# Stack of recurrent, attention, state-space and dilated-attention layers with gated FFNs

A Trainium2 kernel in Tile, and a series of changes to it. Each change is traced through the code, then its result is given.

The kernel runs 512 tokens, with 256 context tokens in the first two mixers, through an HGRN and pooling mixer, softmax attention, a Mamba mixer and dilated attention, with feed-forward phases among them. Projections split weights and activations into float32r high and low parts, and `mm3` adds three matmuls per product into fp32 PSUM banks that stay open across the loop over k. `load_w` streams weights by DMA into the tag `wr`, and ScalarE and VectorE make the split into the tags `wh` and `wl`, three slots each. ScalarE and VectorE evacuate the PSUM tiles that `bank` hands out under one tag, and the residual stream stays in SBUF. Tile derives all semaphores from the tile accesses, and slot waits order the reuse of buffers.

## The inputs

The reference program's inputs, by name, type and shape:

~~~text
x: float32 [1, 512, 1024]
c: float32 [1, 1024]
ctx: float32 [1, 256, 1024]
c_ctx: float32 [1024]
ada_w: float32 [2, 1024, 6144]
ada_b: float32 [2, 6144]
norm_g: float32 [2, 4, 1024]
ab_w_in: float32 [1, 1024, 3072]
ab_w_out: float32 [1, 1024, 1024]
pool_w: float32 [1, 4, 128, 128]
pool_scale: float32 [1, 512]
hg_lower: float32 [2, 2, 512]
hg_onorm_g: float32 [1, 128]
att_w_in: float32 [1, 1024, 1536]
att_w_out: float32 [1, 1024, 1024]
att_qnorm_g: float32 [1, 128]
att_knorm_g: float32 [1, 128]
ffn_w_in: float32 [2, 1024, 5632]
ffn_w_out: float32 [2, 2816, 1024]
a_norm_2: float32 [1, 1024]
ssm_w_in_2: float32 [1, 1024, 6176]
ssm_conv_w_2: float32 [1, 4, 4096]
ssm_conv_b_2: float32 [1, 4096]
ssm_dt_bias_2: float32 [1, 32]
ssm_a_log_2: float32 [1, 32]
ssm_d_2: float32 [1, 32]
ssm_norm_2: float32 [1, 2048]
ssm_w_out_2: float32 [1, 2048, 1024]
kv_norm_2: float32 [1024]
w_kv_2: float32 [1024, 1536]
b_norm_2: float32 [1, 1024]
att_w_q_2: float32 [1, 1024, 3072]
att_w_o_2: float32 [1, 1024, 1024]
ffn_norm_2: float32 [2, 1024]
ffn_w_up_2: float32 [2, 1024, 5632]
ffn_conv_w_2: float32 [2, 3, 5632]
ffn_w_down_2: float32 [2, 2816, 1024]
final_norm_2: float32 [1024]
~~~

## The kernel

This version passes the check below. Parts that the changes do not touch are left out, as marked.

~~~python
import math
from contextlib import ExitStack
import numpy as np
import concourse.bass as bass
import concourse.mybir as mybir
FT = mybir.dt.float32
FR = mybir.dt.float32r
I32 = mybir.dt.int32
U8 = mybir.dt.uint8
BF = mybir.dt.bfloat16
AF = mybir.ActivationFunctionType
OP = mybir.AluOpType
AX = mybir.AxisListType
PSUM = bass.MemoryType.PSUM
P = 128
D = 1024
KT = 8
NH = 4
SEQ = 512
CTX = 256
TOK = SEQ + CTX
HID = 22
EPS = 1e-6
class Params:
    def __init__(self):
        self.off, self.n = {}, 0
    def add(self, name, width):
        self.off[name] = (self.n, width)
        self.n += width
PRM = Params()
# ... lines 31 to 38 left out
def cols(v):
    v = np.asarray(v)
    return np.ascontiguousarray(v.reshape(-1, P).T)
def pack_in(w, order):
    k, n = w.shape
    a = w.reshape(k // P, P, n // P, P).transpose(1, 2, 0, 3)
    return np.ascontiguousarray(a[:, order])
def pack_out(w):
    k, n = w.shape
    return np.ascontiguousarray(w.reshape(k // P, P, n // 512, 512).transpose(1, 2, 0, 3))
def shape_consts():
    c = {}
    i = np.arange(P)
    c["ident"] = np.eye(P, dtype=np.float32)
    lv = np.zeros((P, 8, P), np.float32)
    s, t = i[:, None], i[None, :]
    for n in range(7):
        m = 1 << n
        lv[:, n] = (s // (2 * m) == t // (2 * m)) & (s // m != t // m)
    lv[:, 7] = s == t
    c["levels"] = lv
    iv = np.zeros((P, 4, 2, 8), np.float32)
    for g, w in enumerate((2, 4, 8, 16)):
        h = w // 2
        for t_ in range(h):
            iv[:, g, 0, t_] = np.float32(1.0) / np.float32(t_ + h)
        for e in range(1, h):
            iv[:, g, 1, e] = np.float32(1.0) / np.float32(w - e)
    c["poolinv"] = iv
    t = np.arange(SEQ)
    inv = np.float32(10000.0) ** (-np.arange(32, dtype=np.float32) / np.float32(32))
    g = np.zeros((SEQ, 2, 2, 2, 32), np.float32)
    for half, pos in ((0, t // 64), (1, t % 64)):
        ang = pos.astype(np.float32)[:, None] * inv[None, :]
        for part in range(2):
            g[:, 0, half, part] = np.cos(ang)
            g[:, 1, half, part] = np.sin(ang)
    c["tri"] = (i[:, None] <= i[None, :]).astype(np.float32)
    c["sel64"] = (np.arange(64)[:, None] % 32 == np.arange(32)[None, :]).astype(np.float32)
    neg = np.float32(-1e30)
    q_, s_ = i[:, None], np.arange(2 * P)[None, :]
    rel = q_ + P - s_
# ... lines 81 to 100 left out
    def put(name, a):
        off, w = PRM.off[name]
        a = np.asarray(a).reshape(a.shape[0], -1)
        prm[: a.shape[0], off:off + w] = a
# ... lines 105 to 164 left out
class Body:
    def __init__(self, tc, aps):
        self.tc, self.nc, self.a = tc, tc.nc, aps
        self.es = ExitStack()
    def pool(self, name, bufs=1, es=None, **kw):
        return (es or self.es).enter_context(self.tc.tile_pool(name=name, bufs=bufs, reuse_waits="tile", **kw))
    def setup(self):
        nc = self.nc
        self.cp = self.pool("const")
        self.wp = self.pool("weights")
        self.pses = None
        self.psum()
        cp = self.cp
        self.prm = cp.tile([P, PRM.n], FT, name="prm")
        nc.sync.dma_start(self.prm, self.a["prm"])
        self.ident = cp.tile([P, P], FT, name="ident")
        nc.sync.dma_start(self.ident, self.a["k_ident"])
        self.ones = cp.tile([P, P], FT, name="ones")
        nc.vector.memset(self.ones, 1.0)
        self.mhalf = cp.tile([P, 32], FT, name="mhalf")
        nc.gpsimd.memset(self.mhalf, -0.5)
        self.junk = cp.tile([P, D], BF, name="junk")
        self.junkv = cp.tile([P, D], BF, name="junkv")
    def p(self, name, i=None, n=1):
        off, w = PRM.off[name]
        if i is None:
            return self.prm[:, off:off + w]
        return self.prm[:, off + i:off + i + n]
    def psum(self, **more):
        if self.pses is not None:
            self.pses.close()
        self.pses = ExitStack()
        n = 8 - sum(a * b for a, b in more.values())
        self.ps = self.pool("psum", n, es=self.pses, space=PSUM)
        self.pw = {k: (self.pool("psum" + k, b, es=self.pses, space=PSUM), a) for k, (a, b) in more.items()}
    def wide(self, tag):
        pool, a = self.pw[tag]
        return pool.tile([P, 512 * a], FT, name=tag, tag=tag)
    def bank(self, name="b"):
        return self.ps.tile([P, 512], FT, name=name, tag="s")
    def load_w(self, ap):
        nc = self.nc
        sh = list(ap.shape)
        raw = self.wp.tile(sh, FT, name="wr", tag="wr", bufs=3)
        nc.sync.dma_start(raw, ap)
        h = self.wp.tile(sh, FR, name="wh", tag="wh", bufs=3)
        nc.scalar.activation(h, raw, AF.Copy)
        l = self.wp.tile(sh, FR, name="wl", tag="wl", bufs=3)
        nc.vector.tensor_sub(l, raw, h.bitcast(FT))
        return h, l
    def split(self, h, l, src, scale=None):
        nc = self.nc
        if scale is None:
            nc.scalar.activation(h, src, AF.Copy)
            nc.vector.tensor_sub(l, src, h.bitcast(FT))
        else:
            nc.scalar.activation(h, src, AF.Copy, scale=scale)
            nc.vector.scalar_tensor_tensor(l, src, scale, h.bitcast(FT), op0=OP.mult, op1=OP.subtract)
    def mm3(self, out, wh, wl, xh, xl, first, last):
        mm = self.nc.tensor.matmul
        mm(out, wh, xh, start=first, stop=False)
        mm(out, wh, xl, start=False, stop=False)
        mm(out, wl, xh, start=False, stop=last)
    def rstd(self, ms, n, eps_scale=1.0 / D, eps=EPS):
        g = self.nc.gpsimd
        g.tensor_scalar(ms, ms, eps_scale, eps, op0=OP.mult, op1=OP.add)
        g.tensor_tensor(ms, ms, self.mhalf[:, :n], OP.pow)
    def to_channels(self, pool, xs, G, B, XH, XL, off, more=()):
# ... lines 233 to 235 left out
        for x in xs:
            ms = pool.tile([P, 1], FT, name="ms", tag="ms", bufs=4)
            nc.scalar.activation(self.junk, x, AF.Square, accum_out=ms)
            self.rstd(ms, 1)
            t = pool.tile([P, D], FT, name="xn", tag="xn", bufs=4)
            nc.scalar.activation(t, x, AF.Copy, scale=ms)
            xn.append(t)
        for k in range(KT):
# ... lines 244 to 253 left out
            else:
                t = pool.tile([P, n * P], FT, name="mod", tag="mod", bufs=2)
                nc.scalar.activation(t, src, AF.Identity, bias=B[:, k:k + 1], scale=G[:, k:k + 1])
                self.split(h, l, t)
    def row_bcast(self, pool, col, name):
        nc = self.nc
        dt = pool.tile([P, D], FT, name="diag", tag="diag")
        dg = dt.rearrange("p (a b) -> p a b", a=KT)
        nc.vector.tensor_mul(dg, self.ident[:, None, :].to_broadcast([P, KT, P]),
                             col[:, :, None].to_broadcast([P, KT, P]))
        r = pool.tile([P, D], FT, name=name)
        for hf in range(2):
            b = self.bank("rb")
            nc.tensor.matmul(b, self.ones, dt[:, hf * 512:(hf + 1) * 512], start=True, stop=True)
            nc.scalar.activation(r[:, hf * 512:(hf + 1) * 512], b, AF.Copy)
        return r
    def ada_setup(self):
        nc, cp = self.nc, self.cp
        self.ses = ExitStack()
        self.srow = self.pool("srow", es=self.ses, side="right").tile([P, 2, D], FT, name="srow")
        c = self.a["c"]
        nc.sync.dma_start(self.srow, bass.AP(tensor=c.tensor, offset=c.offset, ap=[[0, P], [D, 2], [1, D]]))
        nc.scalar.activation(self.srow, self.srow, AF.Silu)
        self.mc = {}
        for l in range(2):
            for v in range(2):
                self.mc[l, v] = cp.tile([P, 48], FT, name=f"mc{l}{v}")
    def ada(self, l, part, vecs):
        nc = self.nc
        for j in range(8 * part, 8 * part + 8):
            raw = self.wp.tile([P, D], FT, name="wr", tag="wr", bufs=3)
            nc.sync.dma_start(raw, self.a[f"ada{l}"][:, j])
            for v in vecs:
                nc.vector.scalar_tensor_tensor(self.junkv, raw, 1.0, self.srow[:, v], op0=OP.mult, op1=OP.mult,
                                               accum_out=self.mc[l, v][:, j:j + 1])
        for v in vecs:
            m = self.mc[l, v][:, 8 * part:8 * part + 8]
            nc.vector.tensor_add(m, m, self.p(f"ada_b{l}", 8 * part, 8))
    def mod(self, l, v, part):
        return self.mc[l, v][:, 8 * part:8 * part + 8]
    def gain(self, l, v, part, norm):
        t = self.cp.tile([P, 8], FT, name=f"gain{l}{v}{part}")
        self.nc.vector.scalar_tensor_tensor(t, self.mod(l, v, part), 1.0, self.p(norm), op0=OP.add, op1=OP.mult)
        return t
    def gate_row(self, pool, l, v, part, norm):
        t = self.cp.tile([P, 8], FT, name=f"gate{l}{v}{part}")
        self.nc.vector.tensor_mul(t, self.mod(l, v, part), self.p(norm))
        return self.row_bcast(pool, t, f"grow{l}{v}{part}")
    def in_phase(self, XH, XL, wap, blocks, slices, use):
        for j in blocks:
            wh, wl = self.load_w(wap[:, j])
            for i, (o, n) in enumerate(slices):
                b = self.bank("in")
                for k in range(KT):
                    self.mm3(b[:, :n], wh[:, k], wl[:, k], XH[:, k, o:o + n], XL[:, k, o:o + n], k == 0, k == KT - 1)
                use(j, i, b[:, :n])
    def out_phase(self, pair, wap, nk, tiles, use):
        for hf in range(2):
            acc = [self.bank("acc") for _ in tiles]
            for k0 in range(0, nk, 2):
                wh, wl = self.load_w(wap[:, hf, k0:k0 + 2])
                for k in range(k0, k0 + 2):
                    gh, gl = pair(k)
                    for a, t in zip(acc, tiles):
                        s = slice(t * P, (t + 1) * P)
                        self.mm3(a, gh[:, s], gl[:, s], wh[:, k - k0], wl[:, k - k0], k == 0, k == nk - 1)
            for a, t in zip(acc, tiles):
                use(hf, t, a)
    def residual_norm(self, pool, x_of, row_of):
        nc = self.nc
        st = {}
        def use(hf, t, b):
            if hf == 0:
                y = pool.tile([P, 512], FT, name="y0", tag="y0", bufs=6)
                ms = pool.tile([P, 2], FT, name="yms", tag="yms", bufs=6)
# ... lines 329 to 334 left out
            r = pool.tile([P, 1], FT, name="yr", tag="yr", bufs=6)
# ... lines 336 to 338 left out
            for i, src in ((0, y), (1, b)):
                s = slice(i * 512, (i + 1) * 512)
                tmp = pool.tile([P, 512], FT, name="ytmp", tag="ytmp", bufs=2)
# ... lines 342 to 344 left out
    def x0(self, t):
        return self.ctx[:, t] if t < 2 else self.x[:, t - 2]
    def layer0_mixer(self):
        nc, tc = self.nc, self.tc
        SL = ((0, CTX), (CTX, SEQ))
# ... lines 350 to 353 left out
        MX = mp.tile([P, KT, TOK], FT, name="MX")
        with ExitStack() as es1:
            xt = self.pool("xt0", es=es1)
            XH = xt.tile([P, KT, TOK], FR, name="XH")
            XL = xt.tile([P, KT, TOK], FR, name="XL")
            with self.tc.tile_pool(name="nrm0", bufs=1, reuse_waits="tile") as np_:
                xin = np_.tile([P, 6, D], FT, name="xin")
                nc.sync.dma_start(xin[:, :2], self.a["ctx"])
                nc.sync.dma_start(xin[:, 2:], self.a["x"])
                for v, o, n in ((1, 0, 2), (0, 2, 4)):
                    G = self.gain(0, v, 1, "ng00")
# ... lines 365 to 367 left out
        self.x = self.xp.tile([P, 4, D], FT, name="x")
        self.ctxp = ExitStack()
        self.ctx = self.pool("residc", es=self.ctxp).tile([P, 2, D], FT, name="ctx")
        nc.sync.dma_start(self.ctx, self.a["ctx"])
        nc.sync.dma_start(self.x, self.a["x"])
        with ExitStack() as es2:
            op = self.pool("mixo", es=es2)
            MH = op.tile([P, KT, TOK], FR, name="MH")
            ML = op.tile([P, KT, TOK], FR, name="ML")
# ... lines 377 to 379 left out
            self.out_phase(lambda k: (MH[:, k], ML[:, k]), self.a["w0_out"], KT, range(6),
                           self.residual_norm(op, self.x0, lambda t: rows[1 if t < 2 else 0]))
        es.close()
    def layer0_heads(self, es, XH, XL, MX, SL):
        nc = self.nc
        hp = self.pool("heads", es=es)
        masks = hp.tile([P, 8, P], U8, name="masks")
        for i in (0, 4):
            mf = hp.tile([P, 4, P], FT, name="mf", tag="xkc", bufs=2)
            nc.sync.dma_start(mf, self.a["k_levels"][:, i:i + 4])
            nc.vector.tensor_copy(masks[:, i:i + 4], mf)
        pinv = hp.tile([P, 4, 2, 8], FT, name="pinv")
        nc.sync.dma_start(pinv, self.a["k_poolinv"])
        pw = hp.tile([P, 4, P], FT, name="pw")
        nc.sync.dma_start(pw, self.a["pool_w"])
        hl = self.p("hg_lower").rearrange("p (a b) -> p a b", a=2)
        lb = hp.tile([P, 8], FT, name="lb")
        nlb = hp.tile([P, 8], FT, name="nlb")
        e = hp.tile([P, 2, 8], FT, name="lbe")
# ... lines 399 to 406 left out
        V = hp.tile([P, 6, 512], FT, name="V")
        acc = [self.bank("acc") for _ in range(6)]
        for k0 in range(0, KT, 2):
            wh, wl = self.load_w(self.a["w0_v"][:, 0, k0:k0 + 2])
            for k in range(k0, k0 + 2):
                for t in range(6):
                    s = slice(t * P, (t + 1) * P)
                    self.mm3(acc[t], XH[:, k, s], XL[:, k, s], wh[:, k - k0], wl[:, k - k0], k == 0, k == KT - 1)
        for t in range(6):
            nc.scalar.activation(V[:, t], acc[t], AF.Copy)
        for h in range(NH):
            self.ada(0, (2, 4, 3, 5)[h], (1, 0))
            self.hgrn_head(hp, h, XH, XL, MX, SL, V, masks, lb, nlb)
        for g in range(4):
            self.pool_group(hp, g, XH, XL, MX, SL, pinv, pw)
    def hgrn_head(self, hp, h, XH, XL, MX, SL, V, masks, lb, nlb):
        nc = self.nc
        big = lambda n, w=1, bufs=1: hp.tile([P, w, TOK] if w > 1 else [P, TOK], FT, name=n, tag=n, bufs=bufs)
        q, Gt = big("q"), big("g")
        F2, K2, Q2, T2 = big("F2", 2), big("K2", 2), big("Q2", 2), big("T2", 2)
        def use(j, i, b):
# ... lines 428 to 430 left out
            if r == 0 or r == 3:
                d = (q if r == 0 else Gt)[:, s]
                nc.scalar.activation(d, b, AF.Sigmoid)
                nc.vector.tensor_mul(d, b, d)
            else:
                d = r - 1
                c = d * 4 + h
# ... lines 438 to 442 left out
        A = big("A")
# ... lines 444 to 447 left out
        def half_ap(t, off, m, n):
            base = t[:, 0, off:off + 1]
            return bass.AP(tensor=base.tensor, offset=base.offset,
                           ap=[list(base.ap[0]), [2 * m, n // (2 * m)], [TOK + m, 2], [1, m]])
        tot, toff, nb = F2, 0, TOK
        tnext = 0
        for lv in (7, 0, 1, 2, 3, 4, 5, 6):
# ... lines 455 to 476 left out
            B = nb // 2
            base = tot[:, 0, toff:toff + 1]
            def tap(h0, h1):
                return bass.AP(tensor=base.tensor, offset=base.offset + h0,
                               ap=[list(base.ap[0]), [2, B], [h1 - h0, 2], [0, m]])
# ... lines 482 to 490 left out
        S = {}
        fw, bw = [0, 1, 2, 3, 4, 5], [1, 0, 5, 4, 3, 2]
        ST = hp.tile([P, 2, 6, P], FT, name="ST", tag="ST")
        for d, seq in ((0, fw), (1, bw)):
            for c0 in (0, 4):
# ... lines 496 to 500 left out
                KTm = hp.tile([P, 4, P], FT, name="KTm", tag="KTm", bufs=2)
# ... lines 502 to 515 left out
        oms = hp.tile([P, 6], FT, name="oms", tag="oms", bufs=2)
# ... lines 517 to 532 left out
        for c0, n in ((0, 2), (2, 4)):
            on = hp.tile([P, n, P], FT, name="on", tag="on", bufs=2)
# ... lines 535 to 542 left out
    def pool_group(self, hp, g, XH, XL, MX, SL, pinv, pw):
# ... lines 544 to 546 left out
        W = 8 + CTX + 16 + SEQ + 8
        starts = (8, 8 + CTX + 16)
        U = hp.tile([P, W], FT, name="U", tag="U")
        for a, b in ((0, 8), (8 + CTX, 24 + CTX), (W - 8, W)):
            nc.vector.memset(U[:, a:b], 0.0)
        def use(j, i, b):
            nc.scalar.activation(U[:, starts[i]:starts[i] + SL[i][1]], b, AF.Copy)
        self.in_phase(XH, XL, self.a["w0_in"], [16 + g], SL, use)
        cur, step, n = U, 1, W
        for lvl in range(g + 1):
            nx = hp.tile([P, W], FT, name="C", tag="C", bufs=2)
# ... lines 558 to 560 left out
        Y = hp.tile([P, TOK], FT, name="PY", tag="xkc", bufs=2)
# ... lines 562 to 575 left out
    def ffn_first(self, l, streams, x_of):
        nc = self.nc
        nt = sum(n for _, _, n in streams)
        T = nt * P
        JIT = T > SEQ
        es = ExitStack()
        with ExitStack() as es1:
            xt = self.pool(f"xtf{l}", es=es1)
            XH = xt.tile([P, KT, T], FR, name="XH")
            XL = xt.tile([P, KT, T], FR, name="XL")
            with self.tc.tile_pool(name=f"nrmf{l}", bufs=1, reuse_waits="tile") as np_:
                for v, o, n in streams:
                    G = self.gain(l, v, 4, f"ng{l}2")
                    self.to_channels(np_, [x_of(o + i) for i in range(n)], G, self.mod(l, v, 3), XH, XL, o * P)
            gp = self.pool(f"g{l}", es=es, side="right")
            if JIT:
                GF = gp.tile([P, HID, T], FT, name="GF")
            else:
                GH = gp.tile([P, HID, T], FR, name="GH")
                GL = gp.tile([P, HID, T], FR, name="GL")
            st = {}
            tp = self.pool(f"act{l}", es=es1)
            def use(j, i, b):
                o, n = SL[i]
                if j % 2 == 0:
                    t = tp.tile([P, 512], FT, name="silu", tag="silu", bufs=3)
# ... lines 602 to 610 left out
            SL = [(o * P, n * P) for _, o, n in streams]
# ... lines 612 to 615 left out
        with ExitStack() as es2:
# ... lines 617 to 620 left out
            if JIT:
                def pair(k):
                    h = op.tile([P, T], FR, name="gh", tag="gh", bufs=3)
                    lo = op.tile([P, T], FR, name="gl", tag="gl", bufs=3)
                    self.split(h, lo, GF[:, k])
                    return h, lo
# ... lines 627 to 632 left out
    def layer1_mixer(self):
# ... lines 634 to 636 left out
        QH = ap_.tile([P, 8, SEQ], FR, name="QH")
        QL = ap_.tile([P, 8, SEQ], FR, name="QL")
        KH = ap_.tile([P, 2, TOK], FR, name="KH")
        KL = ap_.tile([P, 2, TOK], FR, name="KL")
        VH = ap_.tile([P, 6, 2 * P], FR, name="VH")
        VL = ap_.tile([P, 6, 2 * P], FR, name="VL")
        with ExitStack() as es1:
            xt = self.pool("xt1", es=es1)
            XH = xt.tile([P, KT, TOK], FR, name="XH")
            XL = xt.tile([P, KT, TOK], FR, name="XL")
            with self.tc.tile_pool(name="nrm1", bufs=1, reuse_waits="tile") as np_:
                for v, o, n in ((1, 0, 2), (0, 2, 4)):
                    G = self.gain(1, v, 1, "ng10")
                    self.to_channels(np_, [self.x0(o + i) for i in range(n)], G, self.mod(1, v, 0), XH, XL, o * P)
            rp = self.pool("rope", es=es1)
            cs = rp.tile([P, 4, 2, P], FT, name="cs")
            nc.sync.dma_start(cs, self.a["k_grid"])
            gr = rp.tile([P, 2, P], FT, name="gr")
# ... lines 655 to 657 left out
            cg = rp.tile([P, 4, 2, 2, P], FT, name="cg")
# ... lines 659 to 661 left out
            def heads_norm(b, n, lat, which, nh):
                ms = rp.tile([P, 4], FT, name="hms", tag="hms", bufs=4)
# ... lines 664 to 668 left out
                x = rp.tile([P, 512], FT, name="hx", tag="hx", bufs=2)
# ... lines 670 to 672 left out
                r = rp.tile([P, 512], FT, name="hr", tag="hr", bufs=2)
# ... lines 674 to 677 left out
                z = rp.tile([P, 512], FT, name="hz", tag="hz", bufs=2)
# ... lines 679 to 686 left out
            def to_heads(r, nh, dh, dl, c):
                tb = self.bank("ht")
                for i in range(nh):
                    nc.tensor.transpose(tb[:, i * P:(i + 1) * P], r[:, i * P:(i + 1) * P], self.ident)
                src = tb[:, :nh * P].rearrange("p (h t) -> p h t", h=nh)
                self.split(dh[:, :, c * P:(c + 1) * P], dl[:, :, c * P:(c + 1) * P], src)
            for hf in (2, 0, 1):
                tiles = range(6) if hf == 2 else range(2, 6)
                acc = {t: self.bank("acc") for t in tiles}
                for k0 in range(0, KT, 2):
                    wh, wl = self.load_w(self.a["w1_in"][:, hf, k0:k0 + 2])
                    for k in range(k0, k0 + 2):
                        for t in tiles:
                            s = slice(t * P, (t + 1) * P)
                            self.mm3(acc[t], XH[:, k, s], XL[:, k, s], wh[:, k - k0], wl[:, k - k0],
                                     k == 0, k == KT - 1)
                for t in tiles:
                    if hf == 2:
                        self.split(VH[:, t], VL[:, t], acc[t][:, 2 * P:])
                        r = heads_norm(acc[t], t, None if t < 2 else t - 2, 1, 2)
                        to_heads(r, 2, KH, KL, t)
                    else:
                        r = heads_norm(acc[t], t, t - 2, 0, 4)
                        to_heads(r, 4, QH[:, 4 * hf:4 * hf + 4], QL[:, 4 * hf:4 * hf + 4], t - 2)
        self.ctxp.close()
        with ExitStack() as es2:
            wp = self.pool("attw", es=es2)
            OH = wp.tile([P, 8, SEQ], FR, name="OH")
            OL = wp.tile([P, 8, SEQ], FR, name="OL")
            self.psum(S=(2, 2))
            scale = P ** -0.5
            with self.tc.tile_pool(name="soft", bufs=1, reuse_waits="tile") as sp:
                for t in range(4):
                    for kv in range(2):
                        PT = sp.tile([P, 4, TOK], FT, name="PT", tag="PT", bufs=2)
                        for h in range(4):
# ... lines 723 to 729 left out
                            mx = sp.tile([P, 3], FT, name="mx", tag="mx", bufs=6)
# ... lines 731 to 737 left out
                        for c in range(6):
# ... lines 739 to 741 left out
                            ph = sp.tile([P, 512], FR, name="ph", tag="ph", bufs=2)
                            pl = sp.tile([P, 512], FR, name="pl", tag="pl", bufs=2)
# ... lines 744 to 755 left out
    def residual_add(self, hf, t, b):
        x = self.x[:, t, hf * 512:(hf + 1) * 512]
        self.nc.vector.tensor_add(x, x, b)
    def xt(self, es, name, norm, more=()):
        pool = self.pool(name, es=es)
        r = []
        for nm in (norm,) + tuple(more):
            r.append((pool.tile([P, KT, SEQ], FR, name=nm + "H"), pool.tile([P, KT, SEQ], FR, name=nm + "L")))
        with self.tc.tile_pool(name=name + "n", bufs=1, reuse_waits="tile") as np_:
            self.to_channels(np_, [self.x[:, t] for t in range(4)], self.p(norm), None, r[0][0], r[0][1], 0,
                             [(self.p(nm), h, l) for nm, (h, l) in zip(more, r[1:])])
        return r
    def conv(self, out, b, taps, n, bias=None):
        nc = self.nc
        last = taps[:, n - 1:n]
        if bias is None:
            nc.scalar.activation(out, b, AF.Copy, scale=last)
        else:
            nc.scalar.activation(out, b, AF.Identity, scale=last, bias=bias)
        for d in range(1, n):
            nc.vector.scalar_tensor_tensor(out[:, d:], b[:, :SEQ - d], taps[:, n - 1 - d:n - d], out[:, d:],
                                           op0=OP.mult, op1=OP.add)
    def mamba(self):
# ... lines 779 to 781 left out
        Y = yp.tile([P, 16, SEQ], FT, name="Y")
        with ExitStack() as es1:
            (XH, XL), = self.xt(es1, "xtm", "a_norm")
            sp = self.pool("ssm", es=es1)
            tri = sp.tile([P, P], FT, name="tri")
            nc.sync.dma_start(tri, self.a["k_tri"])
            s64 = sp.tile([64, 32], FT, name="s64")
            nc.sync.dma_start(s64, self.a["k_sel64"])
            hrow = sp.tile([P, 2, 32], FT, name="hrow")
# ... lines 791 to 795 left out
            wraw = sp.tile([P, KT, 32], FT, name="dtw")
            nc.sync.dma_start(wraw, self.a["wm_dt"])
            dh = sp.tile([P, KT, 32], FR, name="dth")
            dl = sp.tile([P, KT, 32], FR, name="dtl")
# ... lines 800 to 803 left out
            with self.tc.tile_pool(name="soft2", bufs=1, reuse_waits="tile") as tp:
                t = lambda n: tp.tile([32, SEQ], FT, name=n)
# ... lines 806 to 814 left out
                for c in (13, 11, 9, 7, 5, 3):
                    nc.vector.scalar_tensor_tensor(acc, acc, 1.0 / c, w, op0=OP.add, op1=OP.mult)
                nc.vector.scalar_tensor_tensor(acc, acc, 1.0, z, op0=OP.add, op1=OP.mult)
                nc.vector.tensor_scalar(v, v, 0.0, None, op0=OP.max)
                dt = u
                nc.vector.scalar_tensor_tensor(dt, acc, 2.0, v, op0=OP.mult, op1=OP.add)
                b = self.bank("dtt")
                for c in range(4):
                    nc.tensor.transpose(b[:, c * 32:(c + 1) * 32], dt[:, c * P:(c + 1) * P], self.ident[:32, :32])
                c4 = lambda n: sp.tile([P, 4, 32], FT, name=n)
                dtT, acs, eacs, dec, dtds, adt = c4("dtT"), c4("acs"), c4("eacs"), c4("dec"), c4("dtds"), c4("adt")
                nc.scalar.activation(dtT, b[:, :P].rearrange("p (c h) -> p c h", c=4), AF.Copy)
            nc.vector.tensor_mul(adt, dtT, arow[:, None, :].to_broadcast([P, 4, 32]))
            b = self.bank("cs")
# ... lines 829 to 833 left out
            v4 = lambda a: a.rearrange("p (c h) -> p c h", c=4)
            nc.scalar.activation(acs, v4(b[:, :P]), AF.Copy)
            nc.scalar.activation(eacs, acs, AF.Exp)
            nc.scalar.activation(dec, v4(b[:, P:2 * P]), AF.Exp)
            nc.vector.tensor_sub(dtds, v4(b[:, P:2 * P]), acs)
            nc.scalar.activation(dtds, dtds, AF.Exp)
            nc.vector.tensor_mul(dtds, dtds, dtT)
            R2 = sp.tile([64, SEQ], FR, name="R2")
            self.split(R2[:32], R2[32:], b2[:32])
            for g in range(8):
                self.ssd_group(sp, g, XH, XL, Y, tri, s64, drow, dtT, acs, eacs, dec, dtds, R2)
        with ExitStack() as es2:
            op = self.pool("ssmo", es=es2)
            def pair(k):
                h = op.tile([P, SEQ], FR, name="yh", tag="yh", bufs=4)
                lo = op.tile([P, SEQ], FR, name="yl", tag="yl", bufs=4)
                self.split(h, lo, Y[:, k], scale=self.p("ssm_norm", k))
                return h, lo
            self.out_phase(pair, self.a["wm_out"], 16, range(4), self.residual_add)
        es.close()
    def ssd_group(self, sp, g, XH, XL, Y, tri, s64, drow, dtT, acs, eacs, dec, dtds, R2):
        nc = self.nc
        hs = slice(4 * g, 4 * g + 4)
        tl = lambda n, sh, bufs=1, dt=FT: sp.tile(sh, dt, name=n, tag=n, bufs=bufs)
# ... lines 858 to 861 left out
        def use(j, i, b):
            r = j % 4
            ct = (2 * g, 2 * g + 1, 16 + g, 24 + g)[r]
            self.conv(dst[r], b, taps[:, ct], 4, self.p("conv_b", ct))
            nc.scalar.activation(dst[r], dst[r], AF.Silu)
        self.in_phase(XH, XL, self.a["wm_x"], range(4 * g, 4 * g + 4), ((0, SEQ),), use)
        zs = tl("zs", [P, 4, 256])
        zb = [self.bank("zb") for _ in range(2)]
        wz = [self.load_w(self.a["wm_z"][:, g, k0:k0 + 4]) for k0 in (0, 4)]
        for t in range(4):
            s = slice(t * P, (t + 1) * P)
            for k in range(KT):
                wh, wl = wz[k // 4]
                self.mm3(zb[t // 2][:, (t % 2) * 256:(t % 2 + 1) * 256], XH[:, k, s], XL[:, k, s], wh[:, k % 4],
                         wl[:, k % 4], k == 0, k == KT - 1)
        for i in range(2):
            nc.scalar.activation(zs[:, 2 * i:2 * i + 2], zb[i].rearrange("p (c d) -> p c d", c=2), AF.Silu)
        xdt, xD, xds = tl("xdt", [P, 4, 256]), tl("xD", [P, 4, 256]), tl("xds", [P, 4, 256])
        for i in range(2):
# ... lines 881 to 886 left out
            for d_, f in ((xdt, dtT), (xds, dtds), (xD, None)):
                s2 = slice(2 * i, 2 * i + 2)
                m = (drow[:, None, hs, None] if f is None else f[:, s2, hs, None]).to_broadcast([P, 2, 4, 64])
                nc.vector.tensor_mul(d_[:, s2].rearrange("p c (h d) -> p c h d", h=4), src, m)
        BT = tl("BT", [P, 3, P])
        b = self.bank("bt")
        for c in range(3):
            nc.tensor.transpose(b[:, c * P:(c + 1) * P], Bc[:, c * P:(c + 1) * P], self.ident)
        nc.scalar.activation(BT, b[:, :3 * P].rearrange("p (c d) -> p c d", c=3), AF.Copy)
        H = tl("H", [P, 3, 256])
        sb = [self.bank("st") for _ in range(2)]
# ... lines 898 to 915 left out
        M = []
# ... lines 917 to 958 left out
    def conv_ffn(self, l):
        nc = self.nc
        es = ExitStack()
        with ExitStack() as es1:
            (XH, XL), = self.xt(es1, f"xtu{l}", f"ffn_norm{l}")
            gp = self.pool(f"ug{l}", es=es, side="right")
            GH = gp.tile([P, HID, SEQ], FR, name="GH")
            GL = gp.tile([P, HID, SEQ], FR, name="GL")
# ... lines 967 to 969 left out
            def use(j, i, b):
                k, val = j // 2, j % 2
                t = tp.tile([P, SEQ], FT, name="cv", tag=f"cv{val}", bufs=2)
                self.conv(t, b, taps[:, HID * val + k], 3)
                if not val:
                    nc.scalar.activation(t, t, AF.Silu)
                    st[0] = t
                else:
                    nc.vector.tensor_mul(t, t, st[0])
                    self.split(GH[:, k], GL[:, k], t)
# ... lines 980 to 982 left out
    def dilated(self):
# ... lines 984 to 986 left out
        with ExitStack() as es1:
            qx = self.pool("xtq", es=es1)
            QXH = qx.tile([P, KT, SEQ], FR, name="QXH")
            QXL = qx.tile([P, KT, SEQ], FR, name="QXL")
            kp = self.pool("dilkv", es=es1)
            KC = kp.tile([P, 6, SEQ], FT, name="KC")
            V0 = kp.tile([P, 4, 256], FT, name="V0")
            V1 = kp.tile([P, 4, 512], FT, name="V1")
            rt = kp.tile([32, 2, SEQ], FT, name="rt")
            nc.sync.dma_start(rt, self.a["k_rope2"])
            dm = kp.tile([P, 4, P], FT, name="dm")
            nc.sync.dma_start(dm, self.a["k_dmask"])
            selr = kp.tile([P, 4, P], FT, name="selr")
            nc.sync.dma_start(selr, self.a["k_selr"])
            selt = kp.tile([P, 4, 32], FT, name="selt")
# ... lines 1002 to 1004 left out
            def rotated(dst, b):
                nc.scalar.activation(dst, b, AF.Copy)
                sw = rp.tile([32, SEQ], FT, name="sw", tag="sw", bufs=2)
                nc.vector.stream_shuffle(sw, dst[:32], swap)
                nc.vector.tensor_mul(sw, sw, rt[:, 1])
                nc.vector.tensor_mul(dst[:32], dst[:32], rt[:, 0])
                nc.vector.tensor_add(dst[:32], dst[:32], sw)
            with ExitStack() as es2:
                kx = self.pool("xtk", es=es2)
                KXH = kx.tile([P, KT, SEQ], FR, name="KXH")
                KXL = kx.tile([P, KT, SEQ], FR, name="KXL")
                with self.tc.tile_pool(name="nrmd", bufs=1, reuse_waits="tile") as np_:
# ... lines 1017 to 1020 left out
                for nm, dst, w, kb, cls in (("wd_v0", V0, 256, 4, False), ("wd_v1", V1, 512, 2, True)):
                    acc = [self.bank("acc") for _ in range(4)]
                    for k0 in range(0, KT, kb):
                        wh, wl = self.load_w(self.a[nm][:, k0:k0 + kb])
                        for k in range(k0, k0 + kb):
                            for t in range(4):
                                s = slice(t, SEQ, 4) if cls else slice(t * P, (t + 1) * P)
                                self.mm3(acc[t][:, :w], KXH[:, k, s], KXL[:, k, s], wh[:, k - k0], wl[:, k - k0],
                                         k == 0, k == KT - 1)
                    for t in range(4):
                        nc.scalar.activation(dst[:, t], acc[t][:, :w], AF.Copy)
            op = self.pool("dilo", es=es, side="right")
            O = op.tile([P, 8, SEQ], FT, name="O")
            dp = self.pool("dil", es=es1)
            for kv in range(2):
                def project(g):
                    q = dp.tile([P, 4, SEQ], FT, name="Q", tag="Q", bufs=2)
                    b0 = 12 * kv + 4 * g
                    self.in_phase(QXH, QXL, self.a["wd_q"], range(b0, b0 + 4), ((0, SEQ),),
                                  lambda j, i, b: rotated(q[:, j % 4], b))
                    return q
                PB = dp.tile([P, 4, 4, 256], FT, name="PB", tag="PB")
                PC = [dp.tile([P, 4, 4, P], FT, name=f"PC{g}", tag=f"PC{g}") for g in range(2)]
                s0 = dp.tile([P, 2, 4, 4], FT, name="s0", tag="s0", bufs=2)
                sc = dp.tile([P, 4, 2, 2, 4], FT, name="sc", tag="sc", bufs=2)
                nb = dp.tile([P, 3, 4, 4], FT, name="nb", tag="nb", bufs=2)
                def soft(dst, b, mask, mx, neg, den):
                    nc.vector.tensor_tensor_reduce(dst, b, mask, op0=OP.add, op1=OP.max, scale=1.0, scalar=-1e30,
                                                   accum_out=mx)
                    nc.vector.tensor_scalar(neg, mx, -scale, None, op0=OP.mult)
                    nc.scalar.activation(dst, dst, AF.Exp, bias=neg, scale=scale, accum_out=den)
                Q = project(0)
                for t in range(4):
                    for h0 in (0, 2):
                        b = self.bank("s0")
                        for h in (h0, h0 + 1):
                            o = (h - h0) * 256
                            for kb in ((t - 1, t) if t else (t,)):
                                oo = o + (kb - t + 1) * P
                                nc.tensor.matmul(b[:, oo:oo + P], Q[:, h, t * P:(t + 1) * P],
                                                 KC[:, kv, kb * P:(kb + 1) * P], start=True, stop=True)
                            lo = 0 if t else P
                            soft(PB[:, t, h, lo:], b[:, o + lo:o + 256],
                                 dm.rearrange("p a b -> p (a b)")[:, lo:256], s0[:, 0, t, h:h + 1],
                                 nb[:, 0, t, h:h + 1], s0[:, 1, t, h:h + 1])
                for g in range(2):
                    Q = project(1 + g)
# ... lines 1068 to 1074 left out
                            soft(PC[g][:, r, h], b[:, h * P:(h + 1) * P], dm[:, 2 + g], sc[:, r, 0, g, h:h + 1],
                                 nb[:, 1 + g, r, h:h + 1], sc[:, r, 1, g, h:h + 1])
                cb = dp.tile([P, 4, 2, 2, 4], FT, name="cb", tag="cb", bufs=2)
                for t in range(4):
                    b = self.bank("cv")[:, :16]
                    ps_ = slice(32 * t, 32 * t + 32)
                    for r in range(4):
                        nc.tensor.matmul(b, selr[ps_, r],
                                         sc[ps_, r].rearrange("p a b c -> p (a b c)"), start=r == 0, stop=r == 3)
                    nc.scalar.activation(cb[:, t], b.rearrange("p (a b c) -> p a b c", a=2, b=2), AF.Copy)
                mt = dp.tile([P, 4, 4], FT, name="mt", tag="mt", bufs=2)
                fx = dp.tile([P, 3, 4, 4], FT, name="fx", tag="fx", bufs=2)
                nc.vector.tensor_max(mt, s0[:, 0], cb[:, :, 0, 0])
                nc.vector.tensor_max(mt, mt, cb[:, :, 0, 1])
                nc.vector.tensor_sub(fx[:, 0], s0[:, 0], mt)
                for g in range(2):
                    nc.vector.tensor_sub(fx[:, 1 + g], cb[:, :, 0, g], mt)
                nc.scalar.activation(fx, fx, AF.Exp, scale=scale)
                tm = dp.tile([P, 4, 4], FT, name="tm", tag="tm", bufs=2)
                nc.vector.tensor_mul(mt, fx[:, 0], s0[:, 1])
                for g in range(2):
                    nc.vector.tensor_mul(tm, fx[:, 1 + g], cb[:, :, 1, g])
                    nc.vector.tensor_add(mt, mt, tm)
                nc.vector.reciprocal(mt, mt)
                for g in range(3):
                    nc.vector.tensor_mul(fx[:, g], fx[:, g], mt)
                fc = dp.tile([P, 4, 2, 4], FT, name="fc", tag="fc", bufs=2)
                b = self.bank("cf")
                for t in range(4):
                    for r in range(4):
                        nc.tensor.matmul(b[32 * t:32 * t + 32, 8 * r:8 * r + 8], selt[:, r], fx[:, 1:3, t],
                                         start=True, stop=True, tile_position=(0, 32 * t))
                nc.scalar.activation(fc, b[:, :32].rearrange("p (r g h) -> p r g h", r=4, g=2), AF.Copy)
                Ok = O[:, 4 * kv:4 * kv + 4]
                for t in range(4):
                    ob = self.bank("ob")
                    for h in range(4):
                        lo = 0 if t else P
                        nc.vector.tensor_scalar(PB[:, t, h, lo:], PB[:, t, h, lo:], fx[:, 0, t, h:h + 1], None,
                                                op0=OP.mult)
                    kbs = (t - 1, t) if t else (t,)
                    for kb in kbs:
                        self.pv(dp, ob, [PB[:, t, h, (kb - t + 1) * P:(kb - t + 2) * P] for h in range(4)],
                                V0[:, kb, kv * P:(kv + 1) * P], kb == kbs[0], kb == kbs[-1])
                    nc.scalar.activation(Ok[:, :, t * P:(t + 1) * P], ob.rearrange("p (h q) -> p h q", h=4), AF.Copy)
                for r in range(4):
                    ob = self.bank("ob")
# ... lines 1122 to 1126 left out
                                V1[:, r, (2 * g + kv) * P:(2 * g + kv + 1) * P], g == 0, g == 1)
                    o = Ok[:, :, r:SEQ:4]
                    nc.vector.tensor_add(o, o, ob.rearrange("p (h q) -> p h q", h=4))
        op2 = self.pool("dilo2", es=es)
        OH = op2.tile([P, 8, SEQ], FR, name="OH")
        OL = op2.tile([P, 8, SEQ], FR, name="OL")
        for h in range(8):
# ... lines 1134 to 1136 left out
    def pv(self, pool, ob, probs, v, first, last):
        nc = self.nc
        tb = self.bank("pt")
        for h, p in enumerate(probs):
            nc.tensor.transpose(tb[:, h * P:(h + 1) * P], p, self.ident)
        pt = pool.tile([P, 512], FT, name="pt", tag="pt", bufs=2)
        nc.scalar.activation(pt, tb, AF.Copy)
        nc.tensor.matmul(ob, v, pt, start=first, stop=last)
    def final(self):
        nc = self.nc
        with self.tc.tile_pool(name="fin", bufs=1, reuse_waits="tile") as fp:
            g = fp.tile([P, D], FT, name="fg")
            a = self.a["fin"]
            nc.sync.dma_start(g, bass.AP(tensor=a.tensor, offset=a.offset, ap=[[0, P], [1, D]]))
            for t in range(4):
                ms = fp.tile([P, 1], FT, name="fms", tag="fms", bufs=4)
                nc.scalar.activation(self.junk, self.x[:, t], AF.Square, accum_out=ms)
                self.rstd(ms, 1)
                o = fp.tile([P, D], FT, name="fo", tag="fo", bufs=4)
                nc.vector.scalar_tensor_tensor(o, self.x[:, t], ms, g, op0=OP.mult, op1=OP.mult)
                nc.sync.dma_start(self.a["out"][t * P:(t + 1) * P], o)
def body(tc, aps, upto=99):
    K = Body(tc, aps)
# ... lines 1160 to 1172 left out
def kernel(**inputs):
# ... lines 1174 to 1179 left out
    for name, a in arrays.items():
        aps[name] = nc.dram_tensor(name, a.shape, mybir.dt.from_np(a.dtype), kind="ExternalInput").ap()
    aps["out"] = nc.dram_tensor("out", (SEQ, D), FT, kind="ExternalOutput").ap()
# ... lines 1183 to 1187 left out
~~~

## The check

Each version is built for the chip and then run in the instruction-level simulator with its race detector on. The run must end, and the outputs must be finite and agree with the reference within bounds. A version can fail by a data race (a PSUM bank conflict among them), a semaphore race, a deadlock, NaN or inf, wrong values, a read of memory that it has not written, or a refusal by the build. The simulator fills memory that was never written with NaN and refuses most reads of bytes that still belong to an earlier tile. Tile gives a tile its slot at its first write; tiles of one tag take their slots in the order in which the code first writes them, while other ready work may be reordered; a deadlock over slots is found when the kernel is built.

## Change 1, to the kernel above

~~~diff
--- before.py
+++ after.py
@@ -50,7 +50,7 @@
     c = {}
     i = np.arange(P)
     c["ident"] = np.eye(P, dtype=np.float32)
-    lv = np.zeros((P, 8, P), np.float32)
+    lv = np.zeros((P, 8, P), np.uint8)
     s, t = i[:, None], i[None, :]
     for n in range(7):
         m = 1 << n
@@ -384,10 +384,7 @@
         nc = self.nc
         hp = self.pool("heads", es=es)
         masks = hp.tile([P, 8, P], U8, name="masks")
-        for i in (0, 4):
-            mf = hp.tile([P, 4, P], FT, name="mf", tag="xkc", bufs=2)
-            nc.sync.dma_start(mf, self.a["k_levels"][:, i:i + 4])
-            nc.vector.tensor_copy(masks[:, i:i + 4], mf)
+        nc.sync.dma_start(masks, self.a["k_levels"])
         pinv = hp.tile([P, 4, 2, 8], FT, name="pinv")
         nc.sync.dma_start(pinv, self.a["k_poolinv"])
         pw = hp.tile([P, 4, P], FT, name="pw")
@@ -1075,13 +1072,13 @@
                             soft(PC[g][:, r, h], b[:, h * P:(h + 1) * P], dm[:, 2 + g], sc[:, r, 0, g, h:h + 1],
                                  nb[:, 1 + g, r, h:h + 1], sc[:, r, 1, g, h:h + 1])
                 cb = dp.tile([P, 4, 2, 2, 4], FT, name="cb", tag="cb", bufs=2)
+                b = self.bank("cv")
                 for t in range(4):
-                    b = self.bank("cv")[:, :16]
                     ps_ = slice(32 * t, 32 * t + 32)
                     for r in range(4):
-                        nc.tensor.matmul(b, selr[ps_, r],
+                        nc.tensor.matmul(b[:, 16 * t:16 * t + 16], selr[ps_, r],
                                          sc[ps_, r].rearrange("p a b c -> p (a b c)"), start=r == 0, stop=r == 3)
-                    nc.scalar.activation(cb[:, t], b.rearrange("p (a b c) -> p a b c", a=2, b=2), AF.Copy)
+                nc.scalar.activation(cb, b[:, :64].rearrange("p (t a b c) -> p t a b c", t=4, a=2, b=2), AF.Copy)
                 mt = dp.tile([P, 4, 4], FT, name="mt", tag="mt", bufs=2)
                 fx = dp.tile([P, 3, 4, 4], FT, name="fx", tag="fx", bufs=2)
                 nc.vector.tensor_max(mt, s0[:, 0], cb[:, :, 0, 0])
~~~

The change builds `k_levels` as uint8 and loads it straight into `masks`, and gathers the four `cv` results in one PSUM bank, copied once into `cb`. Two things are to be checked: whether `k_levels` reaches the load with the dtype and layout of `masks`, and whether the four column groups of `b`, fed from different partition strips, each keep their sums until that copy.

`lv` is allocated with `np.zeros((P, 8, P), np.uint8)`, and the comparisons stored in it are 0 or 1. `kernel` declares each input with `a.shape` and `mybir.dt.from_np(a.dtype)`, so `k_levels` is a [128, 8, 128] byte tensor, like `masks`. The load moves bytes without a cast, and this place holds.

In pass `t` the stationary operand `selr[ps_, r]` covers partitions 32t to 32t + 31, so each pass uses another row tile of the array. All sixteen matmuls write 128 partitions of the one bank `b`, 16 fp32 columns each. The matmul at t = 0, r = 3 is followed directly by the one at t = 1, r = 0. Their columns, 0-15 and 16-31, are disjoint, both run on PE, and the single copy into `cb` comes after all sixteen, so no wait separates them.

The Trainium skill's PSUM page states that TensorE writes from different row tiles of one tiling mode into one bank and quadrant collide, with an error from four fp32 columns upward. Disjoint columns do not separate them, and issue order is no fence. The two writes race.

Verdict: it fails with a data race.

Result: the version failed with a data race.

~~~text
PsumBankConflict: PSUM bank conflict (core 0): PE WRITE(cv_19936) and the earlier PE WRITE(cv_19936) both use PSUM bank 6, partitions 0-31, and nothing orders them: the earlier instruction is PE instruction #12256 and engine PE is only synchronized with PE instructions through #12252. PSUM collision: two Tensor Engine matmuls from different row tiles (stationary operands at SBUF partitions 0 and 32, tiling mode 32x128) write the same PSUM bank quadrant (partitions 0-127 and 0-127) without ordering. The PE array runs different row tiles of one tiling mode concurrently; on trn2 this is NRT error 1004 (PSUM_COLLISION) at 4 or more fp32 columns per matmul and silently wrong sums at 1-2 columns. Order the two with a semaphore wait, or put them on different banks. (neuron-cc's scheduler fences such pairs, in a pass concourse does not run; Tile serializes the accesses to each PSUM bank.)
[cut]
~~~

## Change 2, to the kernel above

~~~diff
--- before.py
+++ after.py
@@ -190,18 +190,20 @@
         if i is None:
             return self.prm[:, off:off + w]
         return self.prm[:, off + i:off + i + n]
-    def psum(self, **more):
+    def psum(self, p=6, **more):
         if self.pses is not None:
             self.pses.close()
         self.pses = ExitStack()
-        n = 8 - sum(a * b for a, b in more.values())
-        self.ps = self.pool("psum", n, es=self.pses, space=PSUM)
+        n = 8 - p - sum(a * b for a, b in more.values())
+        self.pp = self.pool("psump", p, es=self.pses, space=PSUM) if p else None
+        self.ps = self.pool("psums", n, es=self.pses, space=PSUM)
         self.pw = {k: (self.pool("psum" + k, b, es=self.pses, space=PSUM), a) for k, (a, b) in more.items()}
     def wide(self, tag):
         pool, a = self.pw[tag]
         return pool.tile([P, 512 * a], FT, name=tag, tag=tag)
     def bank(self, name="b"):
-        return self.ps.tile([P, 512], FT, name=name, tag="s")
+        pool = self.pp if name in ("in", "acc") else self.ps
+        return pool.tile([P, 512], FT, name=name, tag="p" if pool is self.pp else "s")
     def load_w(self, ap):
         nc = self.nc
         sh = list(ap.shape)
@@ -414,6 +416,7 @@
                     self.mm3(acc[t], XH[:, k, s], XL[:, k, s], wh[:, k - k0], wl[:, k - k0], k == 0, k == KT - 1)
         for t in range(6):
             nc.scalar.activation(V[:, t], acc[t], AF.Copy)
+        self.psum(4)
         for h in range(NH):
             self.ada(0, (2, 4, 3, 5)[h], (1, 0))
             self.hgrn_head(hp, h, XH, XL, MX, SL, V, masks, lb, nlb)
@@ -713,7 +716,7 @@
             wp = self.pool("attw", es=es2)
             OH = wp.tile([P, 8, SEQ], FR, name="OH")
             OL = wp.tile([P, 8, SEQ], FR, name="OL")
-            self.psum(S=(2, 2))
+            self.psum(0, S=(2, 2))
             scale = P ** -0.5
             with self.tc.tile_pool(name="soft", bufs=1, reuse_waits="tile") as sp:
                 for t in range(4):
@@ -838,10 +841,12 @@
             nc.vector.tensor_sub(dtds, v4(b[:, P:2 * P]), acs)
             nc.scalar.activation(dtds, dtds, AF.Exp)
             nc.vector.tensor_mul(dtds, dtds, dtT)
+            self.psum(3)
             R2 = sp.tile([64, SEQ], FR, name="R2")
             self.split(R2[:32], R2[32:], b2[:32])
             for g in range(8):
                 self.ssd_group(sp, g, XH, XL, Y, tri, s64, drow, dtT, acs, eacs, dec, dtds, R2)
+        self.psum()
         with ExitStack() as es2:
             op = self.pool("ssmo", es=es2)
             def pair(k):
@@ -866,7 +871,7 @@
             nc.scalar.activation(dst[r], dst[r], AF.Silu)
         self.in_phase(XH, XL, self.a["wm_x"], range(4 * g, 4 * g + 4), ((0, SEQ),), use)
         zs = tl("zs", [P, 4, 256])
-        zb = [self.bank("zb") for _ in range(2)]
+        zb = [self.bank("acc") for _ in range(2)]
         wz = [self.load_w(self.a["wm_z"][:, g, k0:k0 + 4]) for k0 in (0, 4)]
         for t in range(4):
             s = slice(t * P, (t + 1) * P)
@@ -1032,6 +1037,7 @@
             op = self.pool("dilo", es=es, side="right")
             O = op.tile([P, 8, SEQ], FT, name="O")
             dp = self.pool("dil", es=es1)
+            self.psum(3)
             for kv in range(2):
                 def project(g):
                     q = dp.tile([P, 4, SEQ], FT, name="Q", tag="Q", bufs=2)
@@ -1127,6 +1133,7 @@
                                 V1[:, r, (2 * g + kv) * P:(2 * g + kv + 1) * P], g == 0, g == 1)
                     o = Ok[:, :, r:SEQ:4]
                     nc.vector.tensor_add(o, o, ob.rearrange("p (h q) -> p h q", h=4))
+        self.psum()
         op2 = self.pool("dilo2", es=es)
         OH = op2.tile([P, 8, SEQ], FR, name="OH")
         OL = op2.tile([P, 8, SEQ], FR, name="OL")
~~~

The change splits PSUM into `psump` for banks named `in` or `acc` and `psums` for the rest, resizes the split at several phase boundaries, and renames `zb` to `acc`. Two things are to be checked: whether `b2` stays readable in `split` after `self.psum(3)` closes its pool, and whether `psump` holds every `acc` bank that each `out_phase` keeps open, including the one over `range(6)`.

`self.split(R2[:32], R2[32:], b2[:32])` reads `b2` in `nc.scalar.activation(h, src, AF.Copy)` and in `nc.vector.tensor_sub(l, src, h.bitcast(FT))`. A tile's release depends on all its accessors, these two included, and the new pools' tiles are written later, in `ssd_group`. `b2` stays readable.

`setup` opens `psump` with six slots, enough for the six `acc` of `layer0_heads`. `self.psum(4)` then leaves four, and `out_phase` over `range(6)` in `layer0_mixer` draws from those. At k = 0 `acc[0]` to `acc[3]` take all four, and the first matmul of `acc[4]` waits. A slot comes free only after `use(hf, t, a)`, which needs the matmul at k = 7.

`wh` has three slots, filled for k0 = 0, 2 and 4. Every weight tile is read for all six tiles, so the one for k0 = 0 stays held while `acc[4]` cannot start. The load for k0 = 6 needs a fourth slot, so `acc[0]` to `acc[3]` stop after k = 5. Banks wait for weights and weights for `acc[4]`'s bank: a deadlock at build.

Verdict: it deadlocks.

Result: the version deadlocked.

~~~text
DeadlockException: Deadlock detected!
Tile wh_3058 (needed by I-3059, InstActivation from kernel.py::213) is waiting for a slot of tag 'wh' (without tag= or offset=, a tile's tag is its name) of pool 'weights' (bufs=3); all of that tag's slots are held by wh_2932, wh_2974, wh_3016.
Tile wr_3212 (needed by I-3213, InstDMACopy from kernel.py::211) is waiting for a slot of tag 'wr' (without tag= or offset=, a tile's tag is its name) of pool 'weights' (bufs=3); all of that tag's slots are held by wr_3056, wr_3128, wr_3170.
Tile acc_2928 (needed by I-2948, InstMatmult from kernel.py::227) is waiting for a slot of tag 'p' of pool 'psump' (bufs=4); all of that tag's slots are held by acc_2924, acc_2925, acc_2926, acc_2927.
If the tiles on a line above must be live at the same time, raise bufs= for their tag or give some of them another tag.
[cut]
~~~

## Change 3, to the kernel above

This one passes the check and is taken as given; later changes start from it.

~~~diff
--- before.py
+++ after.py
@@ -866,7 +866,7 @@
             nc.scalar.activation(dst[r], dst[r], AF.Silu)
         self.in_phase(XH, XL, self.a["wm_x"], range(4 * g, 4 * g + 4), ((0, SEQ),), use)
         zs = tl("zs", [P, 4, 256])
-        zb = [self.bank("zb") for _ in range(2)]
+        zb = [self.bank("acc") for _ in range(2)]
         wz = [self.load_w(self.a["wm_z"][:, g, k0:k0 + 4]) for k0 in (0, 4)]
         for t in range(4):
             s = slice(t * P, (t + 1) * P)
~~~

## Change 4, on top of change 3

~~~diff
--- before.py
+++ after.py
@@ -190,12 +190,13 @@
         if i is None:
             return self.prm[:, off:off + w]
         return self.prm[:, off + i:off + i + n]
-    def psum(self, **more):
+    def psum(self, p=6, **more):
         if self.pses is not None:
             self.pses.close()
         self.pses = ExitStack()
-        n = 8 - sum(a * b for a, b in more.values())
-        self.ps = self.pool("psum", n, es=self.pses, space=PSUM)
+        n = 8 - p - sum(a * b for a, b in more.values())
+        self.pp = self.pool("psump", p, es=self.pses, space=PSUM) if p else None
+        self.ps = self.pool("psums", n, es=self.pses, space=PSUM)
         self.pw = {k: (self.pool("psum" + k, b, es=self.pses, space=PSUM), a) for k, (a, b) in more.items()}
     def wide(self, tag):
         pool, a = self.pw[tag]
@@ -370,6 +371,7 @@
         self.ctx = self.pool("residc", es=self.ctxp).tile([P, 2, D], FT, name="ctx")
         nc.sync.dma_start(self.ctx, self.a["ctx"])
         nc.sync.dma_start(self.x, self.a["x"])
+        self.psum()
         with ExitStack() as es2:
             op = self.pool("mixo", es=es2)
             MH = op.tile([P, KT, TOK], FR, name="MH")
@@ -414,6 +416,7 @@
                     self.mm3(acc[t], XH[:, k, s], XL[:, k, s], wh[:, k - k0], wl[:, k - k0], k == 0, k == KT - 1)
         for t in range(6):
             nc.scalar.activation(V[:, t], acc[t], AF.Copy)
+        self.psum(4)
         for h in range(NH):
             self.ada(0, (2, 4, 3, 5)[h], (1, 0))
             self.hgrn_head(hp, h, XH, XL, MX, SL, V, masks, lb, nlb)
@@ -713,7 +716,7 @@
             wp = self.pool("attw", es=es2)
             OH = wp.tile([P, 8, SEQ], FR, name="OH")
             OL = wp.tile([P, 8, SEQ], FR, name="OL")
-            self.psum(S=(2, 2))
+            self.psum(0, S=(2, 2))
             scale = P ** -0.5
             with self.tc.tile_pool(name="soft", bufs=1, reuse_waits="tile") as sp:
                 for t in range(4):
@@ -838,10 +841,12 @@
             nc.vector.tensor_sub(dtds, v4(b[:, P:2 * P]), acs)
             nc.scalar.activation(dtds, dtds, AF.Exp)
             nc.vector.tensor_mul(dtds, dtds, dtT)
+            self.psum(3)
             R2 = sp.tile([64, SEQ], FR, name="R2")
             self.split(R2[:32], R2[32:], b2[:32])
             for g in range(8):
                 self.ssd_group(sp, g, XH, XL, Y, tri, s64, drow, dtT, acs, eacs, dec, dtds, R2)
+        self.psum()
         with ExitStack() as es2:
             op = self.pool("ssmo", es=es2)
             def pair(k):
@@ -1032,6 +1037,7 @@
             op = self.pool("dilo", es=es, side="right")
             O = op.tile([P, 8, SEQ], FT, name="O")
             dp = self.pool("dil", es=es1)
+            self.psum(3)
             for kv in range(2):
                 def project(g):
                     q = dp.tile([P, 4, SEQ], FT, name="Q", tag="Q", bufs=2)
@@ -1127,6 +1133,7 @@
                                 V1[:, r, (2 * g + kv) * P:(2 * g + kv + 1) * P], g == 0, g == 1)
                     o = Ok[:, :, r:SEQ:4]
                     nc.vector.tensor_add(o, o, ob.rearrange("p (h q) -> p h q", h=4))
+        self.psum()
         op2 = self.pool("dilo2", es=es)
         OH = op2.tile([P, 8, SEQ], FR, name="OH")
         OL = op2.tile([P, 8, SEQ], FR, name="OL")
~~~

The change makes `psum` reserve `p` banks for a pool `psump`, gives `psums` the rest, and calls `psum` at more phase boundaries, leaving `bank` as it was. Two things are to be checked: whether the pool from which `bank` draws holds all the `acc` banks kept open at once, and whether `b2` stays readable in `split` after `self.psum(3)` closes its pool.

`bank` still returns `self.ps.tile([P, 512], FT, name=name, tag="s")`, and `self.ps` is now `psums` with `n = 8 - p` slots. `setup` calls `self.psum()`, so p = 6 and two slots remain; the six banks of `psump` are used by nobody. `layer0_heads` opens six `acc` tiles for `V`. At k = 0 `acc[0]` and `acc[1]` take both slots, and the first matmul of `acc[2]` waits.

A slot comes free only after `nc.scalar.activation(V[:, t], acc[t], AF.Copy)`, which needs the matmul at k = 7 and the weights of k0 = 6. `wh` has three slots, taken for k0 = 0, 2 and 4, and each is held until all six tiles have read it. `acc[2]` cannot read, so k0 = 6 finds no slot and `acc[0]` never ends. The circle is closed. `out_phase` over `range(6)` has the same shortage, but it comes after this phase.

`b2` is read twice by `split`, and its release depends on both reads, so closing its pool takes nothing away. The build deadlocks in `layer0_heads`.

Verdict: it deadlocks.

Result: the version deadlocked.

~~~text
DeadlockException: Deadlock detected!
Tile wh_499 (needed by I-500, InstActivation from kernel.py::212) is waiting for a slot of tag 'wh' (without tag= or offset=, a tile's tag is its name) of pool 'weights' (bufs=3); all of that tag's slots are held by wh_373, wh_415, wh_457.
Tile acc_367 (needed by I-383, InstMatmult from kernel.py::226) is waiting for a slot of tag 's' of pool 'psums' (bufs=2); all of that tag's slots are held by acc_365, acc_366.
Tile U_2614 (needed by I-2615, InstMemset from kernel.py::554) is waiting for a slot of tag 'U' (without tag= or offset=, a tile's tag is its name) of pool 'heads' (bufs=1); all of that tag's slots are held by U_2537.
[cut]
~~~

## Change 5, on top of change 3

~~~diff
--- before.py
+++ after.py
@@ -190,18 +190,20 @@
         if i is None:
             return self.prm[:, off:off + w]
         return self.prm[:, off + i:off + i + n]
-    def psum(self, **more):
+    def psum(self, p=6, **more):
         if self.pses is not None:
             self.pses.close()
         self.pses = ExitStack()
-        n = 8 - sum(a * b for a, b in more.values())
-        self.ps = self.pool("psum", n, es=self.pses, space=PSUM)
+        n = 8 - p - sum(a * b for a, b in more.values())
+        self.pp = self.pool("psump", p, es=self.pses, space=PSUM) if p else None
+        self.ps = self.pool("psums", n, es=self.pses, space=PSUM)
         self.pw = {k: (self.pool("psum" + k, b, es=self.pses, space=PSUM), a) for k, (a, b) in more.items()}
     def wide(self, tag):
         pool, a = self.pw[tag]
         return pool.tile([P, 512 * a], FT, name=tag, tag=tag)
     def bank(self, name="b"):
-        return self.ps.tile([P, 512], FT, name=name, tag="s")
+        pool = self.pp if name in ("in", "acc") else self.ps
+        return pool.tile([P, 512], FT, name=name, tag="p" if pool is self.pp else "s")
     def load_w(self, ap):
         nc = self.nc
         sh = list(ap.shape)
@@ -370,6 +372,7 @@
         self.ctx = self.pool("residc", es=self.ctxp).tile([P, 2, D], FT, name="ctx")
         nc.sync.dma_start(self.ctx, self.a["ctx"])
         nc.sync.dma_start(self.x, self.a["x"])
+        self.psum()
         with ExitStack() as es2:
             op = self.pool("mixo", es=es2)
             MH = op.tile([P, KT, TOK], FR, name="MH")
@@ -414,6 +417,7 @@
                     self.mm3(acc[t], XH[:, k, s], XL[:, k, s], wh[:, k - k0], wl[:, k - k0], k == 0, k == KT - 1)
         for t in range(6):
             nc.scalar.activation(V[:, t], acc[t], AF.Copy)
+        self.psum(4)
         for h in range(NH):
             self.ada(0, (2, 4, 3, 5)[h], (1, 0))
             self.hgrn_head(hp, h, XH, XL, MX, SL, V, masks, lb, nlb)
@@ -713,7 +717,7 @@
             wp = self.pool("attw", es=es2)
             OH = wp.tile([P, 8, SEQ], FR, name="OH")
             OL = wp.tile([P, 8, SEQ], FR, name="OL")
-            self.psum(S=(2, 2))
+            self.psum(0, S=(2, 2))
             scale = P ** -0.5
             with self.tc.tile_pool(name="soft", bufs=1, reuse_waits="tile") as sp:
                 for t in range(4):
@@ -838,6 +842,7 @@
             nc.vector.tensor_sub(dtds, v4(b[:, P:2 * P]), acs)
             nc.scalar.activation(dtds, dtds, AF.Exp)
             nc.vector.tensor_mul(dtds, dtds, dtT)
+            self.psum(3)
             R2 = sp.tile([64, SEQ], FR, name="R2")
             self.split(R2[:32], R2[32:], b2[:32])
             for g in range(8):
@@ -1032,6 +1037,7 @@
             op = self.pool("dilo", es=es, side="right")
             O = op.tile([P, 8, SEQ], FT, name="O")
             dp = self.pool("dil", es=es1)
+            self.psum(3)
             for kv in range(2):
                 def project(g):
                     q = dp.tile([P, 4, SEQ], FT, name="Q", tag="Q", bufs=2)
@@ -1127,6 +1133,7 @@
                                 V1[:, r, (2 * g + kv) * P:(2 * g + kv + 1) * P], g == 0, g == 1)
                     o = Ok[:, :, r:SEQ:4]
                     nc.vector.tensor_add(o, o, ob.rearrange("p (h q) -> p h q", h=4))
+        self.psum()
         op2 = self.pool("dilo2", es=es)
         OH = op2.tile([P, 8, SEQ], FR, name="OH")
         OL = op2.tile([P, 8, SEQ], FR, name="OL")
~~~

The change splits PSUM into `psump` for banks named `in` or `acc` and `psums` for all others, and calls `psum` with new sizes at several phase boundaries. Two things are to be checked: whether `psump` holds the four `acc` banks that `out_phase` keeps open at the end of `mamba`, and whether `b2` stays readable in `split` after `self.psum(3)` closes its pool.

`self.psum(3)` in `mamba` opens `psump` with three slots and `psums` with five. The three serve `ssd_group`, where `in` tiles and the two `acc` tiles of `zb` use them. The closing `out_phase` runs over `range(4)` and names its banks `acc`, so it needs four open at once from these three slots. At k = 0 `acc[0]` to `acc[2]` take them, and the first matmul of `acc[3]` waits. `use` reads the banks only after k = 15.

`pair` writes one `yh` and one `yl` per k, with four slots each. Tiles for k = 0 to 3 fill them, and each is read for all four token tiles, so `acc[3]` keeps every one held. The tile for k = 4 finds no slot, so `acc[0]` to `acc[2]` stop after k = 3 and free no bank. `wh` backs up likewise: three slots hold k0 = 0, 2 and 4, and k0 = 6 waits.

`b2` has two reads in `split`, its release depends on both, and the new pools' tiles are written later, so that place holds. The circle over `acc[3]` deadlocks the build.

Verdict: it deadlocks.

Result: the version deadlocked.

~~~text
DeadlockException: Deadlock detected!
Tile acc_15670 (needed by I-15690, InstMatmult from kernel.py::227) is waiting for a slot of tag 'p' of pool 'psump' (bufs=3); all of that tag's slots are held by acc_15667, acc_15668, acc_15669.
Tile yh_15753 (needed by I-15755, InstActivation from kernel.py::223) is waiting for a slot of tag 'yh' (without tag= or offset=, a tile's tag is its name) of pool 'ssmo' (bufs=4); all of that tag's slots are held by yh_15677, yh_15693, yh_15715, yh_15731.
Tile wh_15787 (needed by I-15788, InstActivation from kernel.py::213) is waiting for a slot of tag 'wh' (without tag= or offset=, a tile's tag is its name) of pool 'weights' (bufs=3); all of that tag's slots are held by wh_15673, wh_15711, wh_15749.
[cut]
~~~
